# A change to a kernel

A Trainium2 kernel in raw Bass. Each change is traced through the code before it is run; then its result is given, and at the end why.

## The inputs

From the reference program:

~~~python
D_MODEL = 1024
BATCH = 1
SEQ = 256
DEPTH = 2
CONV_WIDTH = 512
CONV_GROUPS = 8
CONV_K = 3
MLA_HEADS = 8
MLA_Q_LORA = 256
MLA_KV_LORA = 128
MLA_NOPE = 64
MLA_ROPE = 32
MLA_V = 64
MLA_QK = MLA_NOPE + MLA_ROPE
ROPE_THETA = 10000.0
DIL_PATTERNS = ((128, 1), (512, 4), (2048, 16))
DIL_GROUPS = len(DIL_PATTERNS)
DIL_HEADS = 8
DIL_HEAD_DIM = 64
DIL_WIDTH = DIL_HEADS * DIL_HEAD_DIM
N_BRANCH = 3
Q_BLOCK = 128
EPS = 1e-6
SPLIT_SIZES = ((CONV_WIDTH,) * 4
               + (MLA_Q_LORA, MLA_KV_LORA, MLA_ROPE, MLA_HEADS * MLA_V)
               + (DIL_GROUPS * DIL_WIDTH,) * 3 + (DIL_WIDTH,)
               + (N_BRANCH * D_MODEL,))
SPLIT_POINTS = tuple(int(v) for v in np.cumsum(SPLIT_SIZES)[:-1])
N_IN = int(sum(SPLIT_SIZES))
DEPTH_2 = 1
CTX_LEN = 256
GRID_W = 64
HEAD_DIM = 64
GQA_HEADS = 8
GQA_KV_HEADS = 2
GQA_GROUP = GQA_HEADS // GQA_KV_HEADS
DIFF_HEADS = 4
DIFF_V_DIM = 2 * HEAD_DIM
MIX_WIDTH = GQA_HEADS * HEAD_DIM + DIFF_HEADS * DIFF_V_DIM
def setup_inputs(seed=0):
    out = dict(first_inputs(seed))
    for name, value in second_inputs(seed + 1).items():
        if name != "x":
            out[name + "_2"] = value
    return out
def setup_inputs(seed=0):
    import zlib
    import numpy as np
    out = dict(_drawn_inputs(seed))
    spreads = {}
    factors = {'conv_b': 3.55,
     'q_a_norm_g': 8.0,
     'kv_a_norm_g': 8.0,
     'mla_q_norm_g': 7.841,
     'mla_k_norm_g': 7.309,
     'dil_q_norm_g': 8.0,
     'dil_k_norm_g': 6.934,
     'g_attn_2': 4.295,
     'gqa_q_norm_2': 8.0,
     'gqa_k_norm_2': 8.0,
     'diff_subln_2': 22.935,
     'b_router_2': 42.808,
     'b_in_2': 52.11,
     'b_out_2': 64.0,
     'g_ffn_2': 7.562}
    for name, (base, spread) in spreads.items():
        noise = np.random.default_rng([zlib.crc32(name.encode()), seed]).standard_normal(out[name].shape)
        drawn = base * np.exp(spread * noise) if base else spread * noise
        out[name] = jnp.asarray(drawn.astype(out[name].dtype))
    for name, factor in factors.items():
        out[name] = (out[name] * factor).astype(out[name].dtype)
    return out
~~~

## The kernel

This version passes the check below. Parts that the changes do not touch are left out, as marked.

~~~python
from contextlib import ExitStack
import concourse.bass as bass
from concourse import mybir
F32 = mybir.dt.float32
F32R = mybir.dt.float32r
I32 = mybir.dt.int32
ALU = mybir.AluOpType
ACT = mybir.ActivationFunctionType
AX = mybir.AxisListType
P = 128
T = 256
TT = T // P
D = 1024
DC = D // P
LAYERS = 2
EPS = 1e-6
W = 512
HALF = 64
MQK, MROPE, MHEADS = 96, 32, 8
GROUPS, DHEADS = 3, 8
NEXP = 32
TOPK = 4
SLOTS = 64
MAXJOBS = 16
MASKED = -1.0e30
LRING = 2
PARTS = 3
RING = 4
# ... lines 29 to 31 left out
COL_BZ, COL_DQ, COL_DK, COL_DV, COL_CZ, COL_GATE = 2464, 2976, 4512, 6048, 7584, 8096
N_IN = 11168
# ... lines 34 to 41 stand in the diff
LATENT += [("mkv", None, (h, t)) for h in range(2) for t in range(TT)]
LONG = [("lora", ())] + [(kind, (g,)) for kind in ("dq", "dk", "dv") for g in range(GROUPS)]
LONG += [("z", (0,)), ("z", (1,))]
for n_, (kind, who) in enumerate(LONG):
# ... lines 46 to 61 left out
NU = len(UNITS)
NT = 28
# ... lines 64 to 67 left out
QUARTER = {u: 4 * i for i, (_, u) in enumerate(SPLIT)}
NQ_PREP, NQ_FILL, NQ_MERGED = QUARTER[PREP], QUARTER[FILL], QUARTER[MERGED]
# ... lines 70 to 79 stand in the diff
         if UNITS[u][0] in ("mq", "mkv") or UNITS[u][2][-1] == 0]
MEAN_OF = {u: i for i, us in enumerate(MEANS) for u in us}
# ... lines 82 to 92 left out
JOBS = [("mla", h) for h in range(0, MHEADS, 2)]
# ... lines 94 to 97 left out
for job in JOBS:
# ... lines 99 to 113 left out
BUNITS = [("ka", 0, (t,)) for t in (2, 3, 0, 1)]
# ... lines 115 to 120 left out
BADA = len(BUNITS)
BUNITS += [("ada", (7, 8, 11, 12)[n], (n,)) for n in range(4)]
BQKV = len(BUNITS)
# ... lines 124 to 145 left out
BBANK = [BANKS - 1 if x[0] == "ada" else u % BANKS for u, x in enumerate(BUNITS)]
# ... lines 147 to 155 left out
assert PARKED % 2 == 0
LAYER_PARAMS = dict(norm_g=DC, b_gate=3 * DC, conv_w=12, conv_b=4, q_a=2, kv_a=1, dil_q=3, dil_k=3,
                    mla_q=MQK, mla_k=MQK)
# ... lines 159 to 165 stand in the diff
        out[name] = (at, n)
        at += n
    return out, at
# ... lines 169 to 174 left out
def build(nc, c_in, xT, ctxT, consts, layer_params, block_params, w_in, w_uq, w_ukv, w_out_a, w_out_b, w_out_c,
          w_o, w_ada, w_qkv, w_o2, e_in, eb_in, e_out, eb_out, out, sizes=None, debug=None):
    PER = sizes or CHAINED
    with ExitStack() as ctx:
        def sb(name, shape, dt=F32):
            return ctx.enter_context(nc.sbuf_tensor(name, shape, dt))
        def sem(name):
            return ctx.enter_context(nc.semaphore(name))
        with ExitStack() as before_block:
            def early(name, shape, dt):
                return before_block.enter_context(nc.sbuf_tensor(name, shape, dt))
# ... lines 186 to 189 left out
        assert 2 * PARTS * 2 * W + DC * T <= (RING - LRING) * TILE
# ... lines 191 to 198 stand in the diff
        x = sb("x", [P, DC, T])
# ... lines 200 to 205 left out
        with ExitStack() as before_space:
            before_space.enter_context(nc.sbuf_tensor("before_latent", [P, LATENT_AT], F32))
            latent_r = before_space.enter_context(nc.sbuf_tensor("latent_r", [P, 2 * MHEADS, T], F32R))
# ... lines 209 to 215 stand in the diff
        conv = upper[:, 6144:7168].rearrange("p (c t) -> p c t", t=T)
        tanh_z = upper[:, 7168:7680]
        square = upper[:, 7680:8192]
        square2 = upper[:, 7168:8192].rearrange("p (a n) -> p a n", a=2)
        top = [0]
# ... lines 221 to 234 left out
        varx, rsx = square[:, 0:T], square[:, T:2 * T]
        stat = take(2, 16)
# ... lines 237 to 242 stand in the diff
        phase0 = top[0]
# ... lines 244 to 246 left out
        dv = take(TT, 3 * W)
# ... lines 248 to 261 left out
        squares_x = merged_x = dv.rearrange("p a b -> p (a b)")[:, 0:DC * T].rearrange("p (c t) -> p c t", t=T)
        normed_x = dkT[:, 0:DC, :]
        assert top[0] <= 20888, top[0]
        top[0] = phase0
# ... lines 266 to 271 left out
        bvarx = take(T)
# ... lines 273 to 278 left out
        sub_diag = hc[:, 4:8, :].rearrange("p c (t n) -> p (c t) n", t=TT)
# ... lines 280 to 286 stand in the diff
        va = take(4, P)
# ... lines 288 to 296 left out
        top[0] = routed
# ... lines 298 to 317 left out
        gate = take(TT, NEXP)
# ... lines 319 to 337 left out
        jt, jt2 = (space[:, jt_at + i * MAXJOBS * 96:jt_at + (i + 1) * MAXJOBS * 96].rearrange("p (a b) -> p a b", b=96)
                   for i in range(2))
        jobe = take(MAXJOBS)
        jobs_ = take(MAXJOBS)
# ... lines 342 to 344 left out
        def c_(name):
            a, n = CP[name]
            return cst[:, a:a + n]
# ... lines 348 to 351 left out
        def b_(name, i=0, n=None):
            a, m = BP[name]
            return bpar[:, a + i:a + i + (n or m)]
        ident = c_("ident")
        bank = [ctx.enter_context(nc.psum_tensor(f"bank{i}", [P, W], F32)) for i in range(BANKS)]
        score = ctx.enter_context(nc.psum_tensor("score", [P, 2 * W], F32))
        flip = ctx.enter_context(nc.psum_tensor("flip", [P, W], F32))
        mixed = ctx.enter_context(nc.psum_tensor("mixed", [P, W], F32))
# ... lines 360 to 362 left out
        ada_landed = sem("ada_landed")
        par_ready = sem("par_ready")
        c_loaded = sem("c_loaded")
# ... lines 366 to 377 left out
        unit_done = sem("unit_done")
        bank_free = [sem(f"bank_free{i}") for i in range(BANKS + 2)]
        scored = sem("scored")
        score_free = sem("score_free")
# ... lines 382 to 387 stand in the diff
        copied = sem("copied")
# ... lines 389 to 402 left out
        silu_ready = sem("silu_ready")
# ... lines 404 to 460 left out
        x_ready = sem("x_ready")
# ... lines 462 to 468 stand in the diff
            return l * sum(b == BANK[u] for b in BANK) + sum(b == BANK[u] for b in BANK[:u]) + 2
        def done(l, u):
            return (l + 1) * NU + u + 1
# ... lines 472 to 490 left out
            return NN + FIRST_ROUND[j]
# ... lines 492 to 498 stand in the diff
        F_MOE = len(BFLIPS)
        def tok_place(t, q):
            return ((flip[:, :], score[:, 0:W])[t], (score[:, W:2 * W], bank[BBANK[BQKV]][:, :])[t])[q]
# ... lines 502 to 508 left out
        def block_sync(sp):
            sp.wait_ge(mixed_free, MIXED0 + 1)
# ... lines 511 to 532 left out
            def expert(e, m, first=0):
# ... lines 534 to 558 left out
            sp.wait_ge(unit_done, bdone(NBU - 1))
# ... lines 560 to 569 left out
            with sp.If(n_jobs > 0):
                with sp.Fori(0, n_jobs) as i:
                    e = sp.value_load(jobi[0:1, bass.ds(i, 1)], min_val=0, max_val=NEXP - 1)
                    expert(e, i + NEXP)
            for i in range(DC // 2):
# ... lines 575 to 590 stand in the diff
            pe.sem_inc(mused, 4)
            pe.sem_inc(scattered, 1)
            def start(u):
                tl = BUNITS[u][1]
                before = LAYERS * 16 * NT // LRING if tl % RING < LRING else 0
                pe.wait_ge(landed[tl % RING], before + 16 * (tl // RING + 1))
                pe.wait_ge(bank_free[BBANK[u]], bfreed(u) - 1)
            def place(u):
                return bank[BBANK[u]], ring[:, BUNITS[u][1] % RING, :].rearrange("p (c n) -> p c n", c=DC)
            pe.wait_ge(bsquared, 1)
            for c in range(DC):
                ins = pe.matmul(score[:, W:W + T], ones, ctx_squares[:, c, :], start=c == 0, stop=c == DC - 1)
            ins.then_inc(scored, 1)
            def project(u, parts=(0, 1)):
                kind, _, who = BUNITS[u]
                if 0 in parts:
# ... lines 607 to 613 stand in the diff
                t = who[0]
                n = 256 if kind == "ka" else W
# ... lines 616 to 624 left out
                if 1 in parts:
                    ins.then_inc(unit_done, 1)
            def turn(u):
                r = BTURNED.index(u)
                pe.wait_ge(bqn_ready, r + 1)
                pe.wait_ge(flip_free, FLIP0 + BFLIPS.index(("turn", u)) + 1)
# ... lines 631 to 642 left out
            def mixed_out(u, part, chunks=(0, 1)):
                b, w8 = place(u)
# ... lines 645 to 696 left out
            for j in range(NBJ + 1):
# ... lines 698 to 704 left out
                if j == NGQA + 1:
                    for u in range(BADA - 4, BADA):
                        pe.wait_ge(bank_free[BBANK[u]], bfreed(u))
# ... lines 708 to 717 left out
            pe.wait_ge(score_free, score_left(S_SUB))
            for i in range(2 * DIFFS):
                ins = pe.matmul(score[:, i:i + 1], hc[:, i // TT, (i % TT) * P:(i % TT + 1) * P], ones[:, 0:1],
# ... lines 721 to 730 stand in the diff
                for i in range(4 * k, 4 * k + 4):
                    ins = pe.matmul(score[:, i * P:(i + 1) * P], ones, sub_diag[:, i, :], start=True, stop=True)
                ins.then_inc(spread_done, 1)
            def tokens(i):
                pe.wait_ge(bank_free[BBANK[BQKV + i]], bfreed(BQKV + i))
                if i == 0:
                    pe.wait_ge(wr_ready, 1)
                    pe.wait_ge(score_free, score_left(S_SUB + 1))
                    pe.wait_ge(flip_free, FLIP0 + F_MOE + 1)
                    pe.wait_ge(mixed_free, MIXED0 + M_LOGITS + 1)
                if i % 2:
                    pe.wait_ge(tok_squared, i)
                for t in range(TT):
                    for c in (2 * i, 2 * i + 1):
                        at = (c % 4) * P
                        ins = pe.transpose(tok_place(t, c // 4)[:, at:at + P], x[:, c, t * P:(t + 1) * P], ident)
                ins.then_inc(x_turned, 1)
                if i == 2:
                    pe.matmul(base_place[:, 0:NEXP], ones, wr_sum, start=True, stop=True).then_inc(base_done, 1)
# ... lines 750 to 786 left out
            def expert_in(m, hh, biased, here=False, behind=False):
# ... lines 788 to 797 left out
                for j in range(3):
# ... lines 799 to 806 left out
                    if j == 1:
                        pe.wait_ge(onehot_ready, biased)
                        for which in range(2):
                            for blk in range(2):
                                at = which * D + blk * W
# ... lines 812 to 915 left out
        def block_scalar(act):
            def stream_root(n, s):
                act.wait_ge(bvar, n)
                act.activation(brsx, bvarx, ACT.Sqrt).then_inc(broot, 1)
            for s, (dst, which) in enumerate(((h, 0), (hc, 1))):
                stream_root(s + 1, s)
                for c in range(DC):
                    act.wait_ge(bscaled, s * DC + c + 1)
                    act.activation(dst[:, c, :], dst[:, c, :], ACT.Identity,
                                   bias=mod[:, c, which:which + 1]).then_inc(bh_ready, 1)
            def evacuate_block(u):
                kind, _, who = BUNITS[u]
                b = bank[BBANK[u]]
                if kind in ("qa", "ka"):
                    n = BNORMED.index(u)
                    act.wait_ge(unit_done, bdone(u))
# ... lines 932 to 936 left out
                    act.activation(rs, var, ACT.Sqrt).then_inc(brootu, 1)
# ... lines 938 to 946 stand in the diff
                act.wait_ge(flipped, FLIP0 + BFLIPS.index(("turn", u)) + 1)
                v = flip[:, :].rearrange("p (a t) -> p a t", t=P)
                n = 2 if kind == "ka" else 4
                dst = dict(qa=qaT, ka=kaT, qb=qbT, kb=kbT)[kind][:, 0:n, t * P:(t + 1) * P]
# ... lines 951 to 959 left out
            def squares_of_job(j):
                act.wait_ge(mixed_free, MIXED0 + j + 2)
# ... lines 962 to 997 left out
            for i in range(NBU - BQKV):
                act.wait_ge(x_turned, i + 1)
                for t in range(TT):
                    half = tok_place(t, i // 2)[:, (i % 2) * T:(i % 2 + 1) * T]
# ... lines 1002 to 1060 left out
        def block_vector(dve, link, steps, base):
            def to(shape, v, axis=1):
                return v.unsqueeze(axis).broadcast_to(shape)
# ... lines 1064 to 1067 left out
            dve.tensor_reduce(lam[:, 0:2], lamt, AX.X, ALU.add).then_inc(lam_in, 1)
            DONE_ADA = LAYERS * 4 * ADAS
            link(dve.tensor_tensor(mod[:, 0:DONE_ADA, :], mod[:, 0:DONE_ADA, :],
                                   to([P, DONE_ADA, 2], b_("b_ada", 0, DONE_ADA), 2), ALU.add))
            SH1, SC1, GT1, SH2, SC2, GT2 = (DC * i for i in range(6))
            def scaled(dst, src, s):
                link(dve.scalar_tensor_tensor(out=gs[:, 0, :], in0=mod[:, SC1:SC1 + DC, s], scalar=1.0,
                                              in1=b_("g_attn"), op0=ALU.add, op1=ALU.mult))
                dve.wait_ge(scored, SCORE0 + s + 1)
                dve.tensor_scalar(bvarx, score[:, s * W:s * W + T], 1.0 / D, EPS, ALU.mult, ALU.add).then_inc(score_free, 1)
                dve.wait_ge(score_free, SCORE0 + s + 2)
                dve.sem_inc(bvar, 1)
                dve.wait_ge(broot, s + 1)
                link(dve.reciprocal(brsx, brsx))
                for c in range(DC):
                    dve.scalar_tensor_tensor(out=dst[:, c, :], in0=src[:, c, :], scalar=gs[:, 0, c:c + 1], in1=brsx,
# ... lines 1084 to 1087 left out
            def rotate(v, cos, sin):
# ... lines 1089 to 1091 left out
                for hf in range(2):
                    dst, other = (x_.rearrange("p a (ax n) -> p a ax n", ax=2) for x_ in (r1, v))
# ... lines 1094 to 1098 left out
            def evacuate_block(u):
                kind, _, who = BUNITS[u]
# ... lines 1101 to 1109 left out
                if kind in ("qa", "ka"):
# ... lines 1111 to 1118 left out
                    dst = q if kind == "qa" else kdup.rearrange("p a b -> p (a b)")[:, 0:P]
# ... lines 1120 to 1129 left out
                else:
                    dst = q
# ... lines 1132 to 1147 left out
            for j in range(NBJ + 1):
# ... lines 1149 to 1174 left out
                if j > 0:
                    kind, hd, t = BJOBS[j - 1]
                    dve.wait_ge(mixed_done, MIXED0 + j)
                    at = hd // 2 if kind == "gqa" else 4 + hd
                    dve.tensor_copy(mix[:, at, t * P:(t + 1) * P], mixed[:, 0:P]).then_inc(mixed_free, 1)
            dve.wait_ge(scored, SCORE0 + S_SUB + 1)
            dve.tensor_scalar(sub_var, score[:, 0:2 * DIFFS], 1.0 / P, EPS, ALU.mult, ALU.add).then_inc(score_free, 1)
            dve.wait_ge(score_free, SCORE0 + S_SUB + 2)
# ... lines 1183 to 1185 left out
            for k in range(2):
                dve.tensor_tensor(sub_diag[:, 4 * k:4 * k + 4, :], to([P, 4, P], ident),
                                  to([P, 4, P], sub_rs[:, 4 * k:4 * k + 4], 2), ALU.mult).then_inc(diag_ready, 1)
            for k in range(2):
                pair = mix[:, 4 + 2 * k:6 + 2 * k, :].rearrange("p a t -> p (a t)")
                dve.wait_ge(spread_done, k + 1)
                ins = dve.scalar_tensor_tensor(out=pair, in0=pair, scalar=b_("subln"), in1=score[:, k * W:(k + 1) * W],
# ... lines 1193 to 1200 stand in the diff
            dve.tensor_tensor(wr_shift, wr, to(wide, shift, 2), ALU.mult)
            link(dve.scalar_tensor_tensor(out=ffn_gain, in0=mod[:, SC2:SC2 + DC, 0], scalar=1.0, in1=b_("g_ffn"),
# ... lines 1203 to 1207 left out
            dve.tensor_reduce(wr_sum, wr_shift.rearrange("p c e -> p e c"), AX.X, ALU.add).then_inc(wr_ready, 1)
# ... lines 1209 to 1211 left out
            for u in range(BQKV, NBU):
                n, p = BUNITS[u][2]
                dve.wait_ge(unit_done, bdone(u))
# ... lines 1215 to 1265 left out
            def gates_of(hh, e, where):
                for t in range(TT):
                    quarters = selg[:, t, :].rearrange("p (a s) -> p a s", s=SLOTS)
                    dst = quarters[:, 0::3, :] if hh == 0 else quarters[:, 1:3, :]
# ... lines 1270 to 1282 left out
            dve.tensor_scalar(gate_half, gate, 0.5, None, ALU.mult).then_inc(gate_in, 1)
            dve.wait_ge(gate_in, 2)
            masks_of(0)
            dve.wait_ge(mixed_done, MIXED0 + M_GATE + 1)
            dve.tensor_copy(gateT[0:NEXP, :], mixed[0:NEXP, 0:T]).then_inc(mixed_free, 1)
# ... lines 1288 to 1292 left out
            while s < 96:
                dst = cand[:, k % 2, :]
                dve.tensor_copy(dst[:, 0:s], src[:, 0:s])
                link(dve.tensor_tensor(dst[:, s:96], src[:, s:96], src[:, 0:96 - s], ALU.add))
                src, s, k = dst, 2 * s, k + 1
            link(dve.tensor_copy(jobi[:, MAXJOBS:MAXJOBS + 1], src[:, 95:96]))
# ... lines 1299 to 1307 stand in the diff
                dve.wait_ge(glu_done, m + 1)
                dve.tensor_scalar(glu[:, hh, :], score[:, 0:W], GLU_LIMIT, None, ALU.min).then_inc(glu_free, 1)
# ... lines 1310 to 1318 left out
            def expert_rows(m, hh):
                dve.wait_ge(eout_done, m + 1)
                dve.tensor_copy(ys[0:HALF, hh, :], mixed[0:HALF, :])
                dve.tensor_copy(ys[HALF:P, 1 - hh, :], mixed[HALF:P, :]).then_inc(eout_free, 1)
# ... lines 1323 to 1370 left out
            dve.tensor_scalar(bvarx, score[:, 0:T], 1.0 / D, EPS, ALU.mult, ALU.add).then_inc(bvar, 1)
# ... lines 1372 to 1379 left out
        def columns(weights, a, n):
# ... lines 1381 to 1387 stand in the diff
            def slot_free(l, n):
                m = (n - LRING) % NT
                if m == NT - 1:
# ... lines 1391 to 1395 left out
                else:
                    sp.wait_ge(unit_done, done(layer, max(u for u, x_ in enumerate(UNITS) if x_[1] == m)))
                sp.sem_inc(asked, 1)
            def tile(l, n, dst, src):
                slot_free(l, n)
                sp.dma_start(dst, src).then_inc(landed[n % LRING], 16)
            def slot(n):
                return ring[:, n % LRING, :].rearrange("p (c n) -> p c n", c=DC)
            for l in range(LAYERS):
# ... lines 1405 to 1439 left out
                sp.sem_inc(landed[(NT - 1) % LRING], 16)
            if debug == "layers":
                for b in range(BANKS):
                    sp.wait_ge(bank_free[b], LAYERS * PER_BANK + 1)
# ... lines 1444 to 1448 left out
        def _(pe):
            pe.sem_inc(unit_done, NU)
            pe.sem_inc(quarter_used, NUSED)
            def bank_left(l, u):
# ... lines 1453 to 1463 stand in the diff
                    for c in range(2):
                        ins = pe.matmul(b[:, 0:384], cT[:, c, t * P:(t + 1) * P],
                                        w_uq_sb[:, c, half * 384:(half + 1) * 384], start=c == 0, stop=c == 1)
                elif kind == "mkv":
                    half, t = who
# ... lines 1469 to 1539 left out
            def scores(l, j, step):
                pe.wait_ge(score_free, l * NS + FIRST_STEP[j] + step + 2)
                job = JOBS[j]
# ... lines 1543 to 1559 left out
            def values(l, j):
                job = JOBS[j]
# ... lines 1562 to 1565 left out
                for r, blocks in enumerate(ROUNDS[j]):
# ... lines 1567 to 1574 left out
                    for i, (w, c) in enumerate(blocks):
                        half = slice(HALF * w, HALF * w + HALF)
# ... lines 1577 to 1587 left out
                    if r == len(ROUNDS[j]) - 1:
                        ins.then_inc(mixed_done, 1)
                    if r == 0 and j + 1 < NJ and len(STEPS[j + 1]) == 2:
                        scores(l, j + 1, 1)
            def sums(l, pieces):
                for i in pieces:
                    if i == 0:
                        pe.wait_ge(score_free, l * NS + 1)
                    pe.wait_ge(squared, l * 4 + i + 1)
                    for c in (2 * i, 2 * i + 1):
                        ins = pe.matmul(score[:, 0:T], ones, squares_x[:, c, :], start=c == 0, stop=c == DC - 1)
                    if i == 3:
                        ins.then_inc(scored, 1)
            pe.wait_ge(ones_ready, 1)
            sums(0, range(2))
            for l in range(LAYERS):
                sums(l, range(2, 4))
                if l == 0:
                    pe.wait_ge(silu_ready, 1)
# ... lines 1607 to 1616 left out
                        unit(l, u)
                pe.wait_ge(flip_free, l * NTR + NN + 1)
# ... lines 1619 to 1624 stand in the diff
                    if j > 0:
                        values(l, j - 1)
                    while taken[0] < sum(QUARTERS[:j + 1]):
                        fill(l)
                    if j == 0:
# ... lines 1630 to 1638 stand in the diff
                    for q in range(4):
                        quarter(l, u, q)
                        if u == NU - 2 and q == 1:
# ... lines 1642 to 1644 left out
                block_tensor(pe)
        @block.scalar
# ... lines 1647 to 1653 stand in the diff
                act.activation(square[:, 0:width], src, ACT.Square).then_inc(squares, 1)
            def squares_of_both(l, u, width):
                act.wait_ge(squares_used, l * NG + MEAN_OF[u] + 1)
                act.wait_ge(unit_done, done(l, u))
                act.activation(square2[:, 0, 0:width], bank_of(u)[:, 0:width], ACT.Square)
                act.wait_ge(unit_done, done(l, u + 1))
# ... lines 1660 to 1663 left out
            def unflip(l, n):
                kind, _, who = UNITS[NORMED[n]]
# ... lines 1666 to 1673 left out
                elif kind in ("dq", "dk"):
                    g = who[0]
                    dst = (dqT if kind == "dq" else dkT)[:, 4 * g:4 * g + 4, cols]
                    ins = act.activation(dst, v[:, 0:4, :], ACT.Copy,
                                         scale=l_("dil_q" if kind == "dq" else "dil_k", g, 1))
                else:
                    half = who[0]
                    dst = (mqT if kind == "mq" else mkT)[0:MQK, 4 * half:4 * half + 4, cols]
# ... lines 1682 to 1684 left out
            def evacuate(l, u):
                kind, _, who = UNITS[u]
                b = bank_of(u)
# ... lines 1688 to 1696 stand in the diff
                    squares_of(l, u, mc.rearrange("p a b -> p (a b)"), 384)
                    root(l, u)
# ... lines 1699 to 1704 left out
                act.wait_ge(unit_done, done(l, u))
# ... lines 1706 to 1708 left out
                elif kind == "dv":
                    g, t = who
                    act.activation(dv[:, t, g * W:(g + 1) * W], b[:, :], ACT.Copy).then_inc(free_of(u), 1)
                elif kind in ("z", "az"):
                    z = ZUNITS.index(u)
                    if z:
                        act.wait_ge(free_of(ZUNITS[z - 1]), freed(l, ZUNITS[z - 1]))
# ... lines 1716 to 1852 left out
        def _(dve):
            steps = [0]
            base = [0]
            def link(ins):
                steps[0] += 1
                ins.then_inc(chain, 1)
                dve.wait_ge(chain, base[0] + steps[0])
            dve.memset(ones, 1.0).then_inc(ones_ready, 1)
            for s in (score_free, mixed_free, squares_used, *bank_free):
                dve.sem_inc(s, 1)
            link(dve.memset(up[:, :, 0:2], 0.0))
# ... lines 1864 to 1872 stand in the diff
                dve.tensor_scalar(l_("dil_q"), l_("dil_q"), HALF ** -0.5, None, ALU.mult)
# ... lines 1874 to 1896 left out
            def gained_tables():
                dve.wait_ge(bpar_loaded, 32)
                for kind, name in (("qa", "gqa_q"), ("ka", "gqa_k")):
                    cos, sin = gained[kind]
                    g = b_(name)
                    dve.tensor_tensor(cos, c_("cosx").rearrange("p (t n) -> p t n", t=TT),
                                      g.unsqueeze(1).broadcast_to([P, TT, HALF]), ALU.mult)
                    for hf in range(2):
                        dst, src = (x_.rearrange("p t (ax n) -> p t ax n", ax=2)[:, :, :, 16 * hf:16 * hf + 16]
# ... lines 1906 to 1912 left out
            def normalize(l, u):
                kind, _, who = UNITS[u]
# ... lines 1915 to 1918 left out
                if kind == "mkv":
                    half = who[0]
# ... lines 1921 to 1949 left out
                if kind == "lora":
                    link(dve.tensor_copy(kpe[:, t, :], b[:, 384:416]))
                    link(dve.tensor_scalar(q[:, 0:256], b[:, 0:256], rs[:, r:r + 1], None, ALU.mult))
                    dve.tensor_scalar(q[:, 256:384], b[:, 256:384], rs[:, r + 1:r + 2], None,
                                      ALU.mult).then_inc(free_of(u), 1)
                    dve.wait_ge(free_of(u), freed(l, u))
                    dve.sem_inc(qn_ready, 1)
                elif kind in ("dq", "dk"):
                    link(dve.tensor_tensor(heads(q, HALF), heads(b[:, :], HALF),
                                           rs[:, r:r + 8].unsqueeze(2).broadcast_to([P, 8, HALF]), ALU.mult))
                    dve.sem_inc(free_of(u), 1)
                    dve.sem_inc(qn_ready, 1)
                else:
# ... lines 1963 to 1965 left out
                    if kind == "mq":
                        dve.sem_inc(free_of(u), 1)
                    g = l_("mla_q" if kind == "mq" else "mla_k").unsqueeze(1).broadcast_to([P, 4, MQK])
                    link(dve.tensor_tensor(qh, qh, g, ALU.mult))
                    cs = c_("cosm")[:, t * 32:(t + 1) * 32].rearrange("p (a two n) -> p a two n", a=1, two=2)
                    sn = c_("sinm")[:, t * 32:(t + 1) * 32].rearrange("p (a two n) -> p a two n", a=1, two=2)
                    rotate(qh[:, :, HALF:MQK].rearrange("p a (two n) -> p a two n", two=2), cs, sn,
# ... lines 1973 to 1982 stand in the diff
                p = who[0] if kind == "merge" else who[-1]
                pair = slice(2 * p, 2 * p + 2)
                both = heads(b[:, :], T)
                if kind in ("z", "az"):
                    dve.wait_ge(z_tanh, l * len(ZUNITS) + ZUNITS.index(u) + 1)
                else:
                    dve.wait_ge(unit_done, done(l, u))
# ... lines 1990 to 1994 left out
                elif kind == "ax":
                    dve.wait_ge(free_of(u - 2), freed(l, u - 2))
# ... lines 1997 to 2010 left out
                elif kind == "merge":
# ... lines 2012 to 2014 left out
                    dst = total if br == 0 else heads(mtmp, T)
# ... lines 2016 to 2041 left out
            def mask(l, j, step):
                job = JOBS[j]
# ... lines 2044 to 2087 left out
            def gated(l, j):
                job = JOBS[j]
                dve.wait_ge(mixed_done, l * NM + j + 2)
# ... lines 2091 to 2093 left out
                dst = y[:, job[1] // 2, cols]
                dve.scalar_tensor_tensor(out=dst, in0=mixed[:, 0:n], scalar=0.5, in1=dst,
                                         op0=ALU.mult, op1=ALU.mult).then_inc(mixed_free, 1)
            for l in range(LAYERS):
                base[0] = l * PER["layer"] + start
                steps[0] = 0
                layer_now[0] = l
                dve.wait_ge(scored, l * NS + 1)
                dve.tensor_scalar(varx, score[:, 0:T], 1.0 / D, EPS, ALU.mult, ALU.add).then_inc(score_free, 1)
                dve.wait_ge(rsx_ready, l + 1)
                link(dve.reciprocal(rsx, rsx))
                for n in range(4):
                    for c in (2 * n, 2 * n + 1):
# ... lines 2107 to 2116 left out
                for j in range(NJ + 1):
# ... lines 2118 to 2125 left out
                    if j > 0:
# ... lines 2127 to 2134 stand in the diff
                        convolve(l, j - 3)
# ... lines 2136 to 2138 left out
                dve.wait_ge(free_of(FILL - 1), freed(l, FILL - 1))
                dve.wait_ge(free_of(FILL - 2), freed(l, FILL - 2))
# ... lines 2141 to 2149 left out
def constants():
# ... lines 2151 to 2166 left out
    inv = 10000.0 ** (-np.arange(16, dtype=np.float32) / 16)
    axes = np.stack([tok // 64, tok % 64], axis=2)
    ang = axes[:, :, :, None] * inv.astype(np.float32)
# ... lines 2170 to 2178 stand in the diff
    import numpy as np
    def f(name):
# ... lines 2181 to 2236 left out
~~~

## The check

Each version is built for the chip and then run in the instruction-level simulator with its race detector on. The run must end, and the outputs must be finite and agree with the reference within bounds. A version can fail by a data race, a semaphore race, a deadlock, NaN or inf, wrong values, a read of memory that it has not written, or a refusal by the build. The simulator fills memory that was never written with NaN and refuses most reads of bytes that still belong to an earlier tile.

## Change 1, to the kernel above

~~~diff
--- before.py
+++ after.py
@@ -34,8 +34,9 @@
 LORA = 416
 N_QKV = 2304
 ADAS = 4
-ADA_AFTER = {1: 1, 3: 2, 5: 3, 7: 4, 9: 5, 10: 6, 11: 7}
-ADA_LOAD = {2: 1, 4: 2, 6: 3, 8: 4, 10: 5, 12: 6, 13: 7}
+STACK = 2 * ADAS
+ADA_AFTER = {1: 1, 3: 2, 5: 3, 6: 4, 8: 5, 9: 6, 10: 7}
+ADA_LOAD = {2: 1, 4: 2, 6: 3, 8: 4, 9: 5, 11: 6, 12: 7}
 UNITS = [("ada", None, (0,))]
 HEAD = len(UNITS)
 LATENT = [("mq", None, (h, t)) for h in range(2) for t in range(TT)]
@@ -70,10 +71,12 @@
 assert NQ % PARTS == 0
 NUSED = 3 * (NQ - NQ_MERGED + NQ_FILL) // 4
 BANKS = 4
-SHORT = [u for u, x in enumerate(UNITS) if x[0] in ("ada", "mq", "mkv")]
-BANK = [BANKS + (SHORT.index(u) + 1) % 2 if u in SHORT else (u - sum(v < u for v in SHORT)) % BANKS for u in range(NU)]
-PER_BANK = (NU - len(SHORT)) // BANKS
-assert (NU - len(SHORT)) % BANKS == 0 and len(SHORT) % 2 == 0 and NT % LRING == 0
+SHORT = [u for u, x in enumerate(UNITS) if x[0] in ("mq", "mkv")]
+ROWS = [u for u, x in enumerate(UNITS) if x[0] == "ada"]
+BANK = [BANKS + (SHORT.index(u) + 1) % 2 if u in SHORT else BANKS + 2 if u in ROWS else
+        (u - sum(v < u for v in SHORT + ROWS)) % BANKS for u in range(NU)]
+PER_BANK = (NU - len(SHORT + ROWS)) // BANKS
+assert (NU - len(SHORT + ROWS)) % BANKS == 0 and len(SHORT) % 2 == 0 and NT % LRING == 0
 NORMED = [u for u, x in enumerate(UNITS) if x[0] in ("lora", "dq", "mq", "mkv", "dk")]
 NN = len(NORMED)
 MEANS = [[u] if UNITS[u][0] in ("mq", "mkv") else [u, u + 1] for u in NORMED
@@ -159,7 +162,7 @@
 BLOCK_PARAMS = dict(b_ada=48, g_attn=DC, g_ffn=DC, g_final=DC, subln=1, gqa_q=HALF,
                     gqa_k=HALF, lam=4 * HALF, b_router=NEXP, w_router=DC * NEXP, slide=7 * 16 + P, low=DC)
 CONSTS = dict(ident=P, cosm=2 * 32, sinm=2 * 32, mask=384, dist=GROUPS * 384, iota=2 * P,
-              cosx=2 * 64, sinx=2 * 64, before=P, pick=2, expert=3 * NEXP, start=3 * NEXP, job=MAXJOBS)
+              cosx=2 * 64, sinx=2 * 64, before=P, pick=2 * STACK, expert=3 * NEXP, start=3, job=MAXJOBS)
 def places(widths):
     at, out = 0, {}
     for name, n in widths.items():
@@ -191,8 +194,9 @@
         ring = sb("ring", [P, MRING, TILE])
         cst = sb("cst", [P, NCP])
         ones = sb("ones", [P, P])[:]
-        cvec = sb("cvec", [P, DC, 2])
-        silu = sb("silu", [P, DC, 32])
+        SILU_AT = 2 * STACK - 2
+        silu = sb("silu", [P, DC * 32 + SILU_AT])
+        silu_cols = silu[:, SILU_AT:SILU_AT + DC * 32].rearrange("p (c n) -> p c n", n=32)[:, :, 0:2]
         mod = sb("mod", [P, 48, 2])
         par = sb("par", [P, LAYERS * NLP])
         layer_now = [0]
@@ -209,7 +213,7 @@
         space = sb("space", [P, 20888])
         upper = ring[:, RING:MRING, :].rearrange("p s n -> p (s n)")
         gates = upper[:, 0:3 * DC * T].rearrange("p (c t) -> p c t", t=T)
-        modrow = upper[:, 0:4 * W].rearrange("p (a n) -> p a n", n=W)
+        modrow = upper[:, 0:T]
         w_uq_sb = upper[:, 4 * W:4 * W + 2 * 768].rearrange("p (c n) -> p c n", c=2)
         w_ukv_sb = upper[:, 4 * W + 2 * 768:4 * W + 2 * 768 + D]
         ada_sb = upper[:, 4608:4608 + DC * T].rearrange("p (c n) -> p c n", c=DC)
@@ -237,6 +241,7 @@
         pair_probs = take(3 * 768)
         probs = pair_probs[:, 0:2 * 1024].rearrange("p (a n) -> p a n", a=2)
         turned = take(2, W)
+        cvec = turned[:, 0, 0:2 * DC].rearrange("p (c b) -> p c b", b=2)
         rope = probs[:, 0, :].rearrange("p (a n) -> p a n", a=2)
         mc = probs[:, 0, P:P + 4 * MQK].rearrange("p (a n) -> p a n", a=4)
         cT = probs[:, 1, 0:3 * T].rearrange("p (a n) -> p a n", a=3)
@@ -280,7 +285,7 @@
         top_qa = top[0]
         qaT = take(4, T)
         kaT = take(2, 2 * T)
-        bmodrow = space[:, top_qa:top[0]].rearrange("p (a n) -> p a n", n=W)
+        bmodrow = space[:, top_qa:top_qa + W]
         qbT = take(4, T)
         kbT = take(4, 2 * T)
         ctx_squares = kbT.rearrange("p a t -> p (a t)").rearrange("p (c t) -> p c t", t=T)
@@ -382,6 +387,7 @@
         flipped = sem("flipped")
         flip_free = sem("flip_free")
         mixed_done = sem("mixed_done")
+        rows_ready = sem("rows_ready")
         mixed_free = sem("mixed_free")
         squares = sem("squares")
         squares_used = sem("squares_used")
@@ -462,7 +468,7 @@
         final_ready = sem("final_ready")
         block = ctx.enter_context(nc.Block())
         def bank_of(u):
-            return bank[BANK[u]] if BANK[u] < BANKS else (mixed, score[:, W:2 * W])[BANK[u] - BANKS]
+            return bank[BANK[u]] if BANK[u] < BANKS else (mixed, score[:, W:2 * W], score[:, T:2 * T])[BANK[u] - BANKS]
         def free_of(u):
             return bank_free[BANK[u]]
         def freed(l, u):
@@ -492,7 +498,8 @@
         def bdone(u):
             return (LAYERS + 1) * NU + u + 1
         def bfreed(u):
-            return LAYERS * PER_BANK + sum(b == BBANK[u] for b in BBANK[:u]) + 2
+            return LAYERS * PER_BANK + sum(b == BBANK[u] for v, b in enumerate(BBANK[:u])
+                                           if not BADA <= v < BQKV - 1) + 2
         SCORE0, FLIP0, MIXED0 = LAYERS * NS, LAYERS * NTR, LAYERS * NM
         S_JOBS, S_SUB = 2, 2 + NBJ
         S_FINAL = S_SUB + 1
@@ -575,16 +582,19 @@
                 sp.wait_ge(final_ready, i + 1)
                 sp.dma_start(out[:, 2 * i:2 * i + 2, :], h[:, 2 * i:2 * i + 2, :]).then_inc(stored, 16)
             sp.wait_ge(stored, 16 * (DC // 2))
-        def ada_rows(pe, b, w8, parts):
+        def ada_rows(pe, b, w8, parts, place, places_all):
             for k in parts:
                 for g in range(4):
                     c = 4 * k + g
-                    ins = pe.matmul(b[32 * g:32 * g + 32, :], silu[:, c, :], w8[:, c, :], start=k == 0, stop=k == 1,
+                    at = 32 * c + SILU_AT - 2 * place
+                    ins = pe.matmul(b[32 * g:32 * g + 32, :], silu[:, at:at + 32], w8[:, c, :],
+                                    start=place == 0 and k == 0, stop=place == places_all - 1 and k == 1,
                                     tile_position=(0, 32 * g))
             return ins
-        def pick(pe, rows_, at):
-            for m in range(4):
-                ins = pe.matmul(mixed[:, at + 2 * m:at + 2 * m + 2], rows_[:, m * P:(m + 1) * P], c_("pick"),
+        def pick(pe, rows_, places_all):
+            n = 2 * places_all
+            for m in range(rows_.shape[1] // P):
+                ins = pe.matmul(mixed[:, m * n:(m + 1) * n], rows_[:, m * P:(m + 1) * P], c_("pick")[:, 0:n],
                                 start=True, stop=True)
             return ins
         def block_tensor(pe):
@@ -607,7 +617,7 @@
                     start(u)
                 b, w8 = place(u)
                 if kind == "ada":
-                    ins = ada_rows(pe, b, w8, parts)
+                    ins = ada_rows(pe, b, w8, parts, who[0], 4)
                     if 1 in parts:
                         ins.then_inc(unit_done, 1)
                     return
@@ -721,10 +731,8 @@
                                 start=True, stop=True)
             ins.then_inc(scored, 1)
             pe.wait_ge(mixed_free, MIXED0 + M_ADA + 1)
-            for n in range(4):
-                pe.wait_ge(bank_free[BBANK[BADA + n]], bfreed(BADA + n))
-                ins = pick(pe, bmodrow[:, n, :], 8 * n)
-            ins.then_inc(mixed_done, 1)
+            pe.wait_ge(bank_free[BBANK[BQKV - 1]], bfreed(BQKV - 1))
+            pick(pe, bmodrow, 4).then_inc(mixed_done, 1)
             pe.wait_ge(score_free, score_left(S_SUB + 1))
             for k in range(2):
                 pe.wait_ge(diag_ready, k + 1)
@@ -938,9 +946,9 @@
                 elif kind == "vb":
                     act.wait_ge(unit_done, bdone(u))
                     act.activation(vb[:, who[0], :], b[:, :], ACT.Copy).then_inc(bank_free[BBANK[u]], 1)
-                elif kind == "ada":
+                elif kind == "ada" and u == BQKV - 1:
                     act.wait_ge(unit_done, bdone(u))
-                    act.activation(bmodrow[:, who[0], :], b[:, :], ACT.Copy).then_inc(bank_free[BBANK[u]], 1)
+                    act.activation(bmodrow, b[:, :], ACT.Copy).then_inc(bank_free[BBANK[u]], 1)
             def unturn(u):
                 kind, _, who = BUNITS[u]
                 t = who[0]
@@ -1193,8 +1201,10 @@
                                                op0=ALU.mult, op1=ALU.mult)
             ins.then_inc(mix_ready, 1)
             dve.wait_ge(mixed_done, MIXED0 + M_ADA + 1)
-            dve.tensor_tensor(mod[:, DONE_ADA:48, :], mixed[:, 0:32].rearrange("p (c b) -> p c b", b=2),
-                              to([P, 16, 2], b_("b_ada", DONE_ADA, 16), 2), ALU.add).then_inc(mixed_free, 1)
+            dve.tensor_tensor(mod[:, DONE_ADA:48, :].rearrange("p (s m) b -> p s m b", m=4),
+                              mixed[:, 0:32].rearrange("p (m s b) -> p s m b", m=4, b=2),
+                              to([P, 4, 4, 2], b_("b_ada", DONE_ADA, 16).rearrange("p (s m) -> p s m", m=4), 3),
+                              ALU.add).then_inc(mixed_free, 1)
             dve.wait_ge(mixed_free, MIXED0 + M_ADA + 2)
             wr = b_("w_router").rearrange("p (c e) -> p c e", c=DC)
             wide, shift = [P, DC, NEXP], mod[:, SH2:SH2 + DC, 0]
@@ -1299,9 +1309,12 @@
             link(dve.tensor_tensor(cand0, cand0, src, ALU.mult))
             jshape = [P, MAXJOBS, 96]
             link(dve.tensor_tensor(jt, to(jshape, cand0), to(jshape, c_("job"), 2), ALU.is_equal))
-            for name, dst in (("expert", jobe), ("start", jobs_)):
-                link(dve.tensor_tensor(jt2, jt, to(jshape, c_(name)), ALU.mult))
-                link(dve.tensor_reduce(dst, jt2, AX.X, ALU.add))
+            link(dve.tensor_tensor(jt2, jt, to(jshape, c_("expert")), ALU.mult))
+            link(dve.tensor_reduce(jobe, jt2, AX.X, ALU.add))
+            by_third = "p j (b e) -> p j b e"
+            link(dve.tensor_tensor(jt2.rearrange(by_third, b=3), jt.rearrange(by_third, b=3),
+                                   to([P, MAXJOBS, 3, NEXP], to([P, MAXJOBS, 3], c_("start")), 3), ALU.mult))
+            link(dve.tensor_reduce(jobs_, jt2, AX.X, ALU.add))
             link(dve.tensor_copy(jobi[:, 0:MAXJOBS], jobe))
             dve.sem_inc(table_ready, 1)
             def activate(m, hh):
@@ -1381,7 +1394,7 @@
             return weights[:, a:a + n].rearrange("(c p) n -> p c n", p=P)
         @block.sync
         def _(sp):
-            sp.dma_start(cvec[:].rearrange("p c b -> p (c b)"), c_in).then_inc(c_loaded, 16)
+            sp.dma_start(turned[:, 0, 0:2 * DC], c_in).then_inc(c_loaded, 16)
             for half in range(2):
                 sp.dma_start(x[:, 4 * half:4 * half + 4, :], xT[:, 4 * half:4 * half + 4, :]).then_inc(x_loaded[half], 16)
             sp.dma_start(par[:, :], layer_params.rearrange("p a n -> p (a n)")).then_inc(par_loaded, 16)
@@ -1453,11 +1466,12 @@
                 pe.wait_ge(free_of(u), freed(l, u) - 1)
             def unit(l, u):
                 kind, tl, who = UNITS[u]
-                bank_left(l, u)
                 b = bank_of(u)
+                if kind != "ada":
+                    bank_left(l, u)
                 if kind == "ada":
                     pe.wait_ge(ada_landed, l * (32 * ADAS) + 16 * (who[0] + 1))
-                    ins = ada_rows(pe, b[:, 0:T], ada_sb, (0, 1))
+                    ins = ada_rows(pe, b, ada_sb, (0, 1), who[0], STACK)
                 elif kind == "mq":
                     half, t = who
                     pe.wait_ge(uq_loaded, l * 32 + 32)
@@ -1619,6 +1633,7 @@
                 taken[0] = 0
                 last = max(u for u in range(PREP) if BANK[u] == BANKS + 1)
                 pe.wait_ge(free_of(last), freed(l, last))
+                pe.wait_ge(rows_ready, l + 1)
                 for j in range(NJ + 1):
                     if j < NJ:
                         scores(l, j, 0)
@@ -1630,9 +1645,7 @@
                         last = max(u for u in range(PREP) if BANK[u] == BANKS)
                         pe.wait_ge(free_of(last), freed(l, last))
                         pe.wait_ge(mixed_free, l * NM + 1)
-                        for n in range(ADAS):
-                            ins = pick(pe, modrow[:, n, :], 8 * n)
-                        ins.then_inc(mixed_done, 1)
+                        pick(pe, modrow, STACK).then_inc(mixed_done, 1)
                 for u in range(FILL, MERGED):
                     unit(l, u)
                 for u in range(MERGED, NU, 2):
@@ -1647,7 +1660,7 @@
         def _(act):
             act.wait_ge(c_loaded, 16)
             act.sem_inc(flip_free, 1)
-            act.activation(tanh_z[:, 0:2 * DC], cvec[:].rearrange("p c b -> p (c b)"), ACT.Tanh,
+            act.activation(tanh_z[:, 0:2 * DC], turned[:, 0, 0:2 * DC], ACT.Tanh,
                            scale=0.5).then_inc(ctanh, 1)
             def squares_of(l, u, src, width):
                 act.wait_ge(squares_used, l * NG + MEAN_OF[u] + 1)
@@ -1688,9 +1701,9 @@
                 if kind in ("merge", "out", "ac", "ax", "ab"):
                     return
                 if kind == "ada":
-                    act.wait_ge(unit_done, done(l, u))
-                    half = slice(T * (who[0] % 2), T * (who[0] % 2) + T)
-                    act.activation(modrow[:, who[0] // 2, half], b[:, 0:T], ACT.Copy).then_inc(free_of(u), 1)
+                    if who[0] == STACK - 1:
+                        act.wait_ge(unit_done, done(l, u))
+                        act.activation(modrow, b, ACT.Copy).then_inc(rows_ready, 1)
                     return
                 if kind == "mkv":
                     act.wait_ge(copied, l * 4 + [x for x in range(NU) if UNITS[x][0] == "mkv"].index(u) + 1)
@@ -1864,9 +1877,9 @@
             link(dve.memset(var, 1.0))
             link(dve.memset(silu[:], 0.0))
             dve.wait_ge(ctanh, 1)
-            link(dve.scalar_tensor_tensor(out=silu[:, :, 0:2], in0=tanh_z[:, 0:2 * DC].rearrange("p (c b) -> p c b", b=2),
-                                          scalar=1.0, in1=cvec[:], op0=ALU.add, op1=ALU.mult))
-            dve.tensor_scalar(silu[:, :, 0:2], silu[:, :, 0:2], 0.5, None, ALU.mult).then_inc(silu_ready, 1)
+            link(dve.scalar_tensor_tensor(out=silu_cols, in0=tanh_z[:, 0:2 * DC].rearrange("p (c b) -> p c b", b=2),
+                                          scalar=1.0, in1=cvec, op0=ALU.add, op1=ALU.mult))
+            dve.tensor_scalar(silu_cols, silu_cols, 0.5, None, ALU.mult).then_inc(silu_ready, 1)
             dve.wait_ge(par_loaded, 16)
             for l in range(LAYERS):
                 layer_now[0] = l
@@ -1973,10 +1986,10 @@
                            MROPE).then_inc(qn_ready, 1)
             def evacuate(l, u):
                 kind, _, who = UNITS[u]
+                if kind in ("dv", "gate", "ada"):
+                    return
                 b = bank_of(u)
                 free = free_of(u)
-                if kind in ("dv", "gate", "ada"):
-                    return
                 if u in NORMED:
                     normalize(l, u)
                     return
@@ -2127,8 +2140,9 @@
                         gated(l, j - 1)
                     else:
                         dve.wait_ge(mixed_done, l * NM + 1)
-                        dve.tensor_copy(mod[:, bass.ds(l * 4 * ADAS, 4 * ADAS), :],
-                                        mixed[:, 0:8 * ADAS].rearrange("p (c b) -> p c b", b=2)).then_inc(mixed_free, 1)
+                        dve.tensor_copy(mod[:, l * 4 * ADAS:(l + 1) * 4 * ADAS, :].rearrange("p (s m) b -> p s m b", m=2),
+                                        mixed[:, 0:8 * ADAS].rearrange("p (m s b) -> p s m b", m=2, b=2)
+                                        ).then_inc(mixed_free, 1)
                     if j in (7, 10):
                         low_branch(l, 0 if j == 7 else 1, 1 if j == 7 else 0)
                     if j in (3, 4):
@@ -2170,9 +2184,9 @@
     out["cosx"] = np.stack([np.cos(ang), np.cos(ang)], axis=3)
     out["sinx"] = np.stack([-np.sin(ang), np.sin(ang)], axis=3)
     out["before"] = (p[:, None] < p[None, :])
-    out["pick"] = p[:, None] % 32 == np.arange(2)[None, :]
+    out["pick"] = p[:, None] % 32 == np.arange(2 * STACK)[None, :]
     out["expert"] = np.broadcast_to(np.tile(np.arange(NEXP), 3), (P, 96))
-    out["start"] = np.broadcast_to(np.repeat(np.arange(1, 4) * SLOTS, NEXP), (P, 96))
+    out["start"] = np.broadcast_to(np.arange(1, 4) * SLOTS, (P, 3))
     out["job"] = np.broadcast_to(np.arange(1, MAXJOBS + 1), (P, MAXJOBS))
     return np.concatenate([out[k].reshape(P, -1).astype(np.float32) for k in CONSTS], axis=1)
 def arrange(inputs):
~~~

### Trace

1. Hunks in order.
- `STACK = 8`, new `ADA_AFTER`/`ADA_LOAD`: schedule of the eight ada units per layer.
- `SHORT`/`ROWS`/`BANK`: ada units get bank index 6; mq/mkv keep 4 and 5.
- `CONSTS`: pick 2 to 16 columns, start 96 to 3.
- `silu` becomes a flat 270 columns; `cvec` moves into `turned`.
- `modrow` shrinks to `upper[:, 0:T]`, `bmodrow` to W columns.
- New semaphore `rows_ready`.
- `bank_of`: index 6 is `score[:, T:2 * T]`.
- `bfreed` skips all ada units but the last.
- `ada_rows`/`pick`: eight (block: four) places accumulate in one PSUM group.
- Block PE, ACT and DVE: one copy, one pick, new `mod` order.
- Job table: `start` broadcast over experts.
- Sync, unit, scores entry, ACT evacuate, silu setup and DVE evacuate follow the new names.

2. Silu windows. `at = 32 * c + SILU_AT - 2 * place` with SILU_AT = 14. Values lie at columns 14+32c and 15+32c. For c=0, place 0 the window is 14..45, with values in window columns 0 and 1. For c=3, place 4 it is 102..133, and values 110, 111 fall in columns 8 and 9. For c=7, place 7 it is 224..255, with values 238, 239 in columns 14 and 15. The next chunk's value, at 46+32c, is never inside, since a window ends before 46+32c-2·place. The last read ends at 224+14+32 = 270, the buffer's width. `dve.memset(silu[:], 0.0)` supplies the zeros.

3. Does the row accumulation survive its flags? `start=place == 0 and k == 0` opens each of the four 32-partition quadrants once. The Trainium skill's PSUM page states that such a start clears the bits of the 2 KiB bank in the written quadrants only, so the four column tiles do not clear each other. During PREP the mq/mkv units use `mixed` and `score[:, W:2 * W]`, which are other banks. The printed `sums` start at c=0 comes before the layer's units. No printed line breaks the group.

4. Pick and layout. Output column is m·16 + 2s + b in a layer (m<2, s<8) and m·8 + 2s + b in the block (m<4, s<4). The DVE views `(m s b) -> s m b` put place s, piece m at chunk 2s+m (layer) or 4s+m (block). That matches the old row order. Both total 32 columns. Three free dims also occur in `gained_tables`, so the block add has a form already in use.

5. Constants. The old `start` value for entry (b, e) was 64(b+1). The new broadcast `[P, 16, 3, 32]` gives the same number. `pick[:, 0:8]` for the block selects residues 0..7, the rows of four places.

6. `bank_free` has BANKS+2 = 6 entries, and ada's index is 6. Is `free_of(ada)` called? `unit` skips `bank_left` for ada; ACT's ada branch increments `rows_ready`; DVE returns before `free = free_of(u)`. These lines close the index error in printed code.

7. Block bank counts. `bfreed` of ada 0 to 3 is one number, because units BADA to BQKV-2 are not counted, and only `u == BQKV - 1` increments. Later units in that bank count BQKV-1 once. PE's `bfreed(BQKV - 1)` wait therefore needs exactly ACT's copy before the pick reads `bmodrow`.

8. `cvec` in `turned`. The DMA fills `turned[:, 0, 0:2 * DC]`; ACT waits `c_loaded` 16, DVE waits `ctanh`, and the linked multiply finishes before `silu_ready` work. Printed normalisation comes later on DVE. No earlier writer of `turned` is printed. SBUF use changes by -16+14-79 words per partition, a reduction.

9. `modrow` is written by ACT after ada 7, and PE waits `rows_ready` l+1 before the scores loop and the pick. This also keeps `scores` from overwriting bank 0 of `score` before ACT has read the rows.

10. Load order. ada n follows `ADA_AFTER` key and load n+1 follows `ADA_LOAD` key: 1/2, 3/4, 5/6 become 6/8, 8/9, 9/11, 10/12 further on. The code consuming these tables is left out, so no deadlock is concluded.

11. The new PSUM place. `score` is `[P, 2 * W]` fp32: columns 0..511 are one 2 KiB bank and 512..1023 the next. The old first ada unit used `score[:, W:2 * W]`, the second bank. The new one uses columns 256..511, the same bank as `sums`, which writes `score[:, 0:T]`. Who reads columns 0..255 when ada 0 is issued?

12. Layer 0 by hand. PE finishes c=7 and posts `scored` 1. DVE then runs `dve.tensor_scalar(varx, score[:, 0:T], ...)` and posts `score_free` 2. PE meanwhile waits `silu_ready` 1, posted by DVE earlier in its program and so not implying the `varx` read. Unit 0 is ("ada", None, (0,)). Its waits are `ada_landed` 16 and nothing else, because the hunk removes `bank_left`. PE then issues matmuls over all four quadrants of that bank. No printed wait on `score_free` 2 stands between. In layer 1 the `silu_ready` wait is absent too, and `ada_landed` 128+16 concerns only the weight load.

13. Do disjoint columns save it? The Trainium skill's PSUM page says a TensorE write and a VectorE read in one bank and quadrant collide whether or not they touch the same bytes. The kernel itself honours this: `tokens(1)` writes columns 256..511 of the banks whose first half is in use by ACT only after `pe.wait_ge(tok_squared, i)`, and the context sums sit in a separate bank.

14. Could the omitted lines 1607 to 1616 hold an ordering wait? A wait there on the normalised x before unit 0 would close it. They are not shown. The marker `HEAD` after one ada unit, and the `silu_ready` wait just before, fit an ada unit issued before the normalised x, where the old separate bank needed no such wait.

15. Weighing: arithmetic, layouts, semaphore counts and memory moves close. The open fault is PE writing `score[:, T:2 * T]` while DVE reads `score[:, 0:T]` in the same bank. It would be met at the first ada unit of layer 0. The forecast is a PSUM bank conflict reported as a data race, with a remaining chance that a hidden wait orders the pair.

Verdict before the run: it fails with a data race (chance of passing: 35 in 100).

### Result

The version failed with a data race.

~~~text
PsumBankConflict: PSUM bank conflict (core 0): PE WRITE(score) and the earlier DVE READ(score) both use PSUM bank 4, partitions 0-31, and nothing orders them: the earlier instruction is DVE instruction #11 and engine PE is only synchronized with DVE instructions through #6.
Prior Instruction I-10139 : DVE TensorScalarPtr wait:S[scored]>=1 out=[dt.float32@ring_set+24064:[[24576, 128], [1, 256]]] in=[dt.float32@score_set:[[1024, 128], [1, 256]], 0.0009765625, 0.000001] op0=AluOpType.mult reverse0=False op1=AluOpType.add reverse1=False apply_transpose=False is_tensor_scalar_addr=False is_scalar_tensor_tensor=False is_tensor_tensor_scan=False negate_second_output=False  update:S[score_free]++1
Current Instruction I-565 :  PE Matmult wait:S[ada_landed]>=16 out=[dt.float32@score_set+256:[[1024, 32], [1, 256]]] in=[dt.float32@ring_set+20992:[[24576, 128], [1, 256]], dt.float32@silu_set+14:[[270, 128], [1, 32]]] start_tensor_calc=True stop_tensor_calc=False tile_size=(128, 32) tile_position=(0, 0) 
~~~

## Trying a fix

Step 12 found it: I-565 is ada unit 0 writing `score_set+256` after `ada_landed` 16, and I-10139 is the unordered `varx` read. The repair tried here supplies the `score_free` wait that `bank_left` no longer covers, at `l * NS + 2` in both layers.

~~~diff
--- before.py
+++ after.py
@@ -1471,4 +1471,5 @@
                     bank_left(l, u)
                 if kind == "ada":
+                    pe.wait_ge(score_free, l * NS + 2)
                     pe.wait_ge(ada_landed, l * (32 * ADAS) + 16 * (who[0] + 1))
                     ins = ada_rows(pe, b, ada_sb, (0, 1), who[0], STACK)
~~~

The `varx` read itself raises `score_free` from `l * NS + 1` to `l * NS + 2`, so the wait orders every ada write after it. That read needs only `scored` and earlier DVE work, not an ada unit of the same layer, so no cycle appears. Later increments follow `scores`, hence the wait. The remaining risk is a fault further on in the load order, the shared rows or the block, which the first stop hid. Chance of passing: 80 in 100.

The patched version passed the check.

The patch cures the fault: `score_free` at `l * NS + 2` follows the `varx` read. It gives up the overlap of ada 0 with that read, and one wait before the units would do. The try's "`bank_left` no longer covers" is false: that call waited on `bank_free`, never on `score_free`. The run does not test layer 1's need for the wait alone, and the patched version was not run on a chip. The definition of `NS` and some `score_free` increments are left out, so the count for layer 1 rests on the printed waits that use `l * NS`, such as `l * NS + 1` in `sums`.

## Why change 1 failed

In the kernel before the change the first ada unit wrote `score[:, W:2 * W]`, another 2 KiB bank than that of `score[:, 0:T]`, so it needed no order with the `varx` read. The separate bank protected these lines, not the dropped call of `bank_left`.

The deciding rule is on the Trainium skill's PSUM page: a TensorE write and a VectorE read may not meet in one bank and quadrant. On a chip an overlap means `PSUM_COLLISION`, status 1004 and wrong data in `varx`. No run here shows whether timing would bring the two together.

The trace in hindsight. The forecast before the run was right, and for the right cause: step 12 decided it, with the bank sharing of step 11.

Step 10 is false. "1/2, 3/4, 5/6 become 6/8, 8/9, 9/11, 10/12 further on": the first three pairs are unchanged. 7/8, 9/10, 10/12 and 11/13 become 6/8, 8/9, 9/11 and 10/12, so no key moves later. Its "load n+1" rests on omitted code; the printed value at each `ADA_LOAD` key is n.

Step 14 guessed at the left-out lines; the result shows that nothing orders this pair in layer 0. No run stopped at the layer 1 case of step 12. The patched version passed with one added wait, so the check found no second fault behind the first.

To carry over. When a PSUM output moves into the unused columns of a bank, list the other engines' reads and writes of that bank in the quadrants that the output touches, and find the wait that orders each with the new write; disjoint columns do not separate them.
